# Transformer trunk: feed-forward blocks, gated convolution, and local plus compressed attention

A Trainium2 kernel in Tile, and a series of changes to it. Each change is traced through the code, then its result is given.

The residual stream stays in eight tiles `h[c]`, each 128 channels by 256 tokens. Each tile of `xs` stores an activation as a rounded high half in columns 0–255 and its remainder in columns 256–511, and the class `Stream` loads weights and splits them into `wh` and `wl` with ScalarE and VectorE. TensorE multiplies `wh` by both halves and `wl` by the high half into PSUM, where tag "mm" has two tiles of two banks and tag "a" four tiles of one bank; `total` adds the two halves. `first_tiles` starts the first feed-forward block group by group over `GROUPS` as its inputs become ready. The attention steps are issued in the order of the words in `ORDER`, with data dependencies and slot releases ordering the engines.

## The inputs

The reference program's inputs, by name, type and shape:

~~~text
x: float32 [1, 256, 1024]
ffn1_norm: float32 [2, 1024]
ffn1_w_in: float32 [2, 1024, 5632]
ffn1_w_out: float32 [2, 2816, 1024]
mix_norm: float32 [2, 1024]
ffn2_norm: float32 [2, 1024]
ffn2_w_in: float32 [2, 1024, 5632]
ffn2_w_out: float32 [2, 2816, 1024]
conv_w_in: float32 [1, 1024, 3072]
conv_w: float32 [1, 3, 1024]
conv_w_out: float32 [1, 1024, 1024]
attn_w_q: float32 [1, 1024, 1072]
attn_q_norm: float32 [1, 64]
attn_w_o: float32 [1, 1024, 1024]
kv_norm: float32 [1024]
w_kv: float32 [1024, 1536]
k_norm: float32 [3, 64]
cmp_pe_k: float32 [32, 64]
cmp_pe_v: float32 [32, 64]
cmp_w1_k: float32 [2048, 128]
cmp_w2_k: float32 [128, 64]
cmp_w1_v: float32 [2048, 128]
cmp_w2_v: float32 [128, 64]
rel_bias: float32 [32, 16]
~~~

## The kernel

This version passes the check below. Parts that the changes do not touch are left out, as marked.

~~~python
import math
import numpy as np
import concourse.bass as bass
import concourse.tile as tile
from concourse import mybir
from concourse._compat import with_exitstack
F32 = mybir.dt.float32
F32R = mybir.dt.float32r
I32 = mybir.dt.int32
AF = mybir.ActivationFunctionType
ALU = mybir.AluOpType
AX = mybir.AxisListType
P = 128
T = 256
D = 1024
FF = 2816
NF = FF // P
ND = D // P
EPS = 1e-6
NEG = -1e30
NB = 32
OHW = 512
G_FFN1, G_MIX, G_FFN2, G_KV, G_CONV, G_Q, G_K = 0, 16, 32, 48, 56, 80, 81
S_PE, S_W2, S_ID, S_CM, S_N = 0, 32, 160, 288, 289
G_N = 84
KW = 768
NWARM = 8
GROUPS = ((0,), (1,), (2,), (3,), (4, 5), (6, 7))
NBUF = 6
CHUNK = 2048
ORDER = """
GT F qs_0 F qr_0 qs_1 qr_1 root GC recip GA WA_0 qn_0 F F qn_1 QT_0 WA_1
QC_0 GX F WD_0 S_0 WD_1 WA_2 exp F F WD_2 M_0_1 GE E_0_1 F M_0_0 R_0_1 F
GD E_0_0 S_1 R_0_0 M_1_1 N_0_1 M_1_0 F E_1_1 F R_1_1 QT_1 E_1_0 N_0_0 F CM_0 R_1_0 CX_0
N_1_1_d CE_0 F CR_0 F F QC_1 F S_2 SQ_0 SQ_1 RD_0 RD_1 CG_0 M_2_0 M_2_1 T_0_0 CI_0
T_0_1 WA_3 C_0_0 N_1_0 NW CL_0 T_1_0 S_3 E_2_0 R_2_0 N_2_0 H_0 QM_0 CP_0 QM_1 QT_2 T_1_1 M_3_1
C_0_1 H_1 M_3_0 E_2_1 R_2_1 N_2_1 CH_0 T_2_0 CPC_0 CM_1 QC_2 C_1_1 C_2_0_d E_3_0 S_4 C_1_0 R_3_0 N_3_0
QT_3 T_2_1 M_4_0 CH_1 X_1 E_3_1 M_4_1 QC_3 C_2_1_d R_3_1 E_4_0 H_2 CH_2_d CX_1 S_5 M_5_0 M_5_1 CM_2
CE_1 E_4_1 N_3_1 CX_2 CR_1 CG_1 T_3_0 C_3_0_d X_0 CE_2 V_0 R_4_1 O_0 N_4_1 P_0 S_6 E_5_0 T_3_1
R_4_0 H_3 CR_2 V_1 C_3_1 CI_1 CL_1 M_6_0 M_6_1 T_4_1 CP_1 E_6_0 C_4_1 CPC_1 CG_2 O_1 E_5_1 S_7
N_4_0_d CH_3_d R_5_0 T_4_0 P_1 C_4_0_d X_3 H_4 CI_2 R_6_0 M_7_1 R_5_1 CH_4_d E_6_1 R_6_1 X_2 V_2 V_3
N_5_0 O_2 P_2 CL_2 O_3 N_5_1 CP_2 CPC_2 T_5_0 P_3 T_5_1 X_5 C_5_0_d H_5 WA_4 X_4 N_6_0 C_5_1
V_4 CH_5 M_7_0 V_5 CM_3 CX_3 T_6_0 O_4 CE_3 P_4 WO_0_a WD_3 WA_5 E_7_0 O_5 N_6_1_d T_6_1 WO_1_a
H_6 CR_3 WO_2_a E_7_1 WD_4 R_7_0 WD_5 CG_3 P_5 R_7_1 N_7_1_d CI_3 C_6_1 C_6_0_d T_7_1 CL_3 CP_3 CH_6
CPC_3 C_7_1 WA_6 N_7_0 WA_7 WD_6 WO_3_a T_7_0 X_7 X_6 H_7 V_6 C_7_0_d WD_7 CH_7 O_6 V_7 P_6
WO_3_b WO_2_b WO_1_b O_7 WA_8 P_7 WO_0_b WO_3_c WO_0_c WO_1_c WD_8 WO_2_c
"""
@with_exitstack
def trunk(ctx, tc, A, out):
    nc = tc.nc
    ve, ac, pe, po, sy = nc.vector, nc.scalar, nc.tensor, nc.gpsimd, nc.sync
    cp = ctx.enter_context(tc.tile_pool(name="cp", bufs=1))
    sb = ctx.enter_context(tc.tile_pool(name="sb", bufs=1))
    ps = ctx.enter_context(tc.tile_pool(name="ps", bufs=1, space=bass.MemoryType.PSUM))
    dr = ctx.enter_context(tc.tile_pool(name="dr", bufs=1, space=bass.MemoryType.DRAM))
    ctx.enter_context(tc.manual_schedule())
    uid = [0]
    def mk(shape, tag, bufs, dt=F32, pool=None):
        uid[0] += 1
        return (pool or sb).tile(list(shape), dt, tag=tag, name=f"{tag}_{uid[0]}", bufs=bufs)
    def one(shape, name, dt=F32):
        return cp.tile(list(shape), dt, tag=name, name=name)
    def bank(shape=(P, 512)):
        return mk(shape, "a", 4, pool=ps)
    def bank2():
        return mk([P, 2, 512], "mm", 2, pool=ps)
    def act(shape=(P, 512), dt=F32R):
        return mk(shape, "act", 22, dt)
    def t2(shape=(P, 512), dt=F32):
        return mk(shape, "t2", 7, dt)
    def t1(shape=(P, T)):
        return mk(shape, "t1", 6)
    def sm(shape):
        return mk(shape, "sm", 24)
    class Halves:
        def __init__(self):
            self.t = [act(), act()]
        def __getitem__(self, at):
            c = at[1]
            return self.t[c.start // 512][at[0], c.start % 512:c.start % 512 + c.stop - c.start]
    class Stream:
        def __init__(self):
            self.src, self.where, self.units = [], [], []
            self.loaded = self.at = self.freed = 0
            self.stage = {}
            self.half = []
            self.spare, self.gone = set(), 0
            self.limit, self.cap = NBUF, 1 << 20
        def add(self, src, lo=0, hi=None, joint=0):
            hi = src.shape[1] if hi is None else hi
            while lo < hi:
                n = min(CHUNK, hi - lo)
                for u in range(max(n // 1024, 1)):
                    self.where.append((len(self.src), u, joint))
                self.src.append(src[:, lo:lo + n])
                lo += n
        def load(self, c):
            while self.loaded <= min(c, len(self.src) - 1):
                st = mk([P, CHUNK], "ws", 3)
                src = self.src[self.loaded]
                sy.dma_start(st[:, :src.shape[1]], src)
                self.stage[self.loaded] = st
                self.loaded += 1
        def room(self):
            i = len(self.units) + len(self.half)
            if i >= min(len(self.where), self.cap):
                return False
            return i in self.spare or i - sum(s < i for s in self.spare) < self.freed + self.limit
        def high(self):
            if not self.room():
                return
            i = len(self.units) + len(self.half)
            c, u, joint = self.where[i]
            self.load(c)
            src = self.stage[c][:, u * 1024:min((u + 1) * 1024, self.src[c].shape[1])]
            if joint:
                parts = []
                n = src.shape[1] // joint
                for x, tag in enumerate(("wh", "wl")[:-(-n // 4) if joint == P else 1]):
                    k = 4 if joint == P else n
                    t = mk([P, k, 2, joint], tag, NBUF, F32R)
                    v = src[:, x * k * joint:(x + 1) * k * joint].rearrange("p (k m) -> p k m", k=k)
                    ac.copy(t[:, :, 0], v)
                    parts.append((v, t))
                self.half.append(parts)
            elif i in self.spare:
                h = Halves()
                for x in range(2):
                    ac.copy(h.t[x], src[:, x * 512:(x + 1) * 512])
                self.half.append((src, h))
            else:
                h = mk([P, 1024], "wh", NBUF, F32R)
                ac.copy(h, src)
                self.half.append((src, h))
            if i + 1 < len(self.where) and self.where[i + 1][0] != c:
                self.load(c + 2)
        def low(self):
            if not self.half:
                return
            half = self.half.pop(0)
            if isinstance(half, list):
                for v, t in half:
                    ve.tensor_tensor(out=t[:, :, 1], in0=v, in1=t[:, :, 0].bitcast(F32), op=ALU.subtract)
                self.units.append(tuple(t for _, t in half))
                return
            src, h = half
            if isinstance(h, Halves):
                l = Halves()
                for x in range(2):
                    ve.tensor_tensor(out=l.t[x], in0=src[:, x * 512:(x + 1) * 512], in1=h.t[x].bitcast(F32), op=ALU.subtract)
                self.units.append((h, l))
                return
            l = mk([P, 1024], "wl", NBUF, F32R)
            ve.tensor_tensor(out=l, in0=src, in1=h.bitcast(F32), op=ALU.subtract)
            self.units.append((h, l))
        def pump(self, n=NBUF):
            while n > 0 and (self.half or self.room()):
                if not self.half:
                    self.high()
                self.low()
                n -= 1
        def take(self, n=1):
            while len(self.units) < self.at + n:
                self.pump(1)
            r = self.units[self.at:self.at + n]
            self.at += n
            return r
        def done(self, n=1, pump=True):
            self.freed += sum(i not in self.spare for i in range(self.gone, self.gone + n))
            self.gone += n
            if pump:
                self.pump()
    W = Stream()
# ... lines 174 to 222 left out
    row_d = dr.tile([16, OHW], F32, tag="row", name="row_d")
# ... lines 224 to 235 left out
    def new_xs():
        return [mk([P, 512], "xs", 8, F32R) for _ in range(8)]
    class Norm:
        def __init__(self, sets):
            self.sets = sets
            self.sq = mk([P, T], "sq", 1)
        def high(self, c):
            for xs, g in self.sets:
                ac.activation(xs[c][:, :T], h[c], AF.Copy, scale=gt[:, g + c:g + c + 1])
        def low(self, c):
            for xs, g in self.sets:
                ve.scalar_tensor_tensor(out=xs[c][:, T:], in0=h[c], scalar=gt[:, g + c:g + c + 1], in1=xs[c][:, :T].bitcast(F32),
                                        op0=ALU.mult, op1=ALU.subtract)
        def tile(self, c, add=True):
            self.high(c)
            self.low(c)
            if add:
                self.squares(c)
        def squares(self, c):
# ... lines 255 to 260 left out
            if c == ND - 1:
                self.parts = t2([P, 2, T], F32R)
                po.tensor_copy(out=self.parts[:, 0], in_=self.sq)
                po.tensor_tensor(out=self.parts[:, 1], in0=self.sq, in1=self.parts[:, 0].bitcast(F32), op=ALU.subtract)
        def rows(self):
            pb = bank()
            for x in range(2):
                pe.matmul(pb[:, :T], ones.bitcast(F32R), self.parts[:, x], start=(x == 0), stop=(x == 1))
            s = t1()
            ac.activation(s, pb[:, :T], AF.Sqrt, scale=1.0 / D, bias=epst)
            r = mk([P, T], "R", 2)
            ve.reciprocal(r, s)
            return r
        def cols(self):
            pb = bank()
            for tt in range(2):
                pe.matmul(pb[:, tt:tt + 1], self.sq[:, tt * P:(tt + 1) * P], ones[:, :1], start=True, stop=True)
            s = sm([P, 2])
            ac.activation(s, pb[:, :2], AF.Sqrt, scale=1.0 / D, bias=epst)
            r = mk([P, 2], "rc", 2)
            ve.reciprocal(r, s)
            return r
    def a_pass(todo, last=7):
        for o, u, xs, ks in todo:
            for k in ks:
                pe.matmul(o, u[0][:, k * P:(k + 1) * P], xs[k], start=(k == 0), stop=False)
        for o, u, xs, ks in todo:
            for k in ks:
                pe.matmul(o[:, :T], u[1][:, k * P:(k + 1) * P], xs[k][:, :T], start=False, stop=(k == last))
    def split(src, dst):
        ac.copy(dst[:, :T], src)
        ve.tensor_tensor(out=dst[:, T:], in0=src, in1=dst[:, :T].bitcast(F32), op=ALU.subtract)
    def total(o, n):
        r = t2([P, n, T])
        ac.copy(r, o[:, :, T:])
        ve.tensor_tensor(out=r, in0=o[:, :, :T], in1=r, op=ALU.add)
        return r
    def times(r, R, n):
        ve.tensor_tensor(out=r, in0=r, in1=R[:, None, :].to_broadcast([P, n, T]), op=ALU.mult)
    def weave(gen, n=3):
        for i, _ in enumerate(gen):
            if i < n:
                W.pump(1)
        W.pump()
    def ffn_evac(r, R, hid):
# ... lines 306 to 313 left out
        hid.append(hd)
    def a_group(parts, xs, late=False, mid=None):
        us = W.take(len(parts))
        if not late and mid is None:
            a_pass([(o, u, xs, range(8)) for o, u in zip(parts, us)])
        else:
            a_pass([(o, u, xs, range(6)) for o, u in zip(parts, us)])
            a_pass([(o, u, xs, [6]) for o, u in zip(parts, us)])
            if mid is not None:
                mid()
            a_pass([(o, u, xs, [7]) for o, u in zip(parts, us)])
        W.done(len(parts), False)
    def ffn_in(xs, norm, R=None, bg=None, pre=None, sums=(), rms=None):
        hid, sums = [], list(sums)
        box = [R]
        n0 = len(sums)
        def mid():
            if pre is not None:
                pre()
            box[0] = norm.rows()
        for f in range(n0, NF):
            o = bank2()
            if f == n0 and n0:
                box[0] = rms(o)
            else:
                a_group([o[:, 0], o[:, 1]], xs, f == 0 and R is None, mid if f == 1 and R is None else None)
            sums.append(total(o, 2))
            if box[0] is None:
                W.pump()
            for _ in range(0 if box[0] is None else 2 if len(sums) > 1 and f % 2 == 0 else 1):
                weave(ffn_evac(sums.pop(0), box[0], hid))
            if bg is not None:
                bg(f)
        return hid
    def out_evac(o, c, factor, norm, prep=True):
        for x in range(2):
            ve.scalar_tensor_tensor(out=h[c], in0=o[:, x * T:(x + 1) * T], scalar=factor, in1=h[c], op0=ALU.mult, op1=ALU.add)
        if prep and c < ND - 1:
            W.low()
        norm.tile(c)
        if prep:
            if c == ND - 1:
                W.low()
            W.high()
    def out_proj(lhs, factor, norm, final=False):
        n, i, u = len(lhs), 0, None
        head = []
        if n == 8:
            head = [(bank(), W.take()[0]) for _ in range(3)]
            a_pass([(o, u, lhs, range(7)) for o, u in head])
        for c in range(len(head)):
            o, u = head[c]
            a_pass([(o, u, lhs, [7])])
            W.done(1, False)
            out_evac(o, c, factor, norm)
        for c in range(len(head), ND - final):
            o = bank()
            run = []
            for k in range(n):
                if i % 8 == 0:
                    u, = W.take()
                q = slice(i % 8 * P, (i % 8 + 1) * P)
                run.append((u[0][:, q], u[1][:, q], i % 8 == 7))
                i += 1
            first = n - (c == 0 and n != 8)
            for ks in (range(first), range(first, n)):
                for k in ks:
                    pe.matmul(o, run[k][0], lhs[k], start=(k == 0), stop=False)
                for k in ks:
                    pe.matmul(o[:, :T], run[k][1], lhs[k][:, :T], start=False, stop=(k == n - 1))
                    if run[k][2]:
                        W.done(1, k < n - 1)
            out_evac(o, c, factor, norm, n != 8 or c not in (5, 6))
        if final:
            us = W.take((i + n + 7) // 8 - i // 8 - (i % 8 > 0))
            us = ([u] if i % 8 else []) + us
            w = [[us[(i % 8 + k) // 8][x][:, (i + k) % 8 * P:((i + k) % 8 + 1) * P] for x in range(2)] for k in range(n)]
            lo, hi = bank(), bank()
            for k in range(n):
                pe.matmul(lo[:, :T], w[k][0], lhs[k][:, T:], start=(k == 0), stop=(k == n - 1))
            ve.scalar_tensor_tensor(out=h[c + 1], in0=lo[:, :T], scalar=factor, in1=h[c + 1], op0=ALU.mult, op1=ALU.add)
            for k in range(n):
                pe.matmul(hi[:, :T], w[k][0], lhs[k][:, :T], start=(k == 0), stop=False)
                pe.matmul(hi[:, :T], w[k][1], lhs[k][:, :T], start=False, stop=(k == n - 1))
            ve.scalar_tensor_tensor(out=h[c + 1], in0=hi[:, :T], scalar=factor, in1=h[c + 1], op0=ALU.mult, op1=ALU.add)
            norm.tile(c + 1)
        W.pump()
    xs = new_xs()
    nm = Norm([(xs, G_FFN1)])
    sq = [t2([P, 2, T]) for _ in range(4)]
    def square(k):
        ac.activation(sq[k // 2][:, k % 2], h[k], AF.Square)
    def first_tiles():
        o = [bank2(), bank2()]
        w = [[mk([P, 2, 4, P], t, NBUF, F32R) for t in ("wh", "wl")] for _ in range(4)]
        for g in GROUPS:
            ks = slice(g[0] % 4, g[-1] % 4 + 1)
            for k in g:
                if k == 2:
                    ve.tensor_scalar(out=xs[k][:, :T], in0=h[k], scalar1=gt[:, G_FFN1 + k:G_FFN1 + k + 1], scalar2=None, op0=ALU.mult)
                    nm.low(k)
                else:
                    nm.tile(k, False)
            for f in range(2):
                wh, wl = w[2 * f + g[0] // 4]
                ac.copy(wh[:, :, ks], parts[f, g])
                ve.tensor_tensor(out=wl[:, :, ks], in0=parts[f, g], in1=wh[:, :, ks].bitcast(F32), op=ALU.subtract)
            if g == (1,):
                square(0)
                square(1)
            if g == (4, 5):
                square(2)
                square(3)
            if g == (2,):
                for z in (slice(0, T), slice(T, 512)):
                    for f in range(2):
                        for u in range(2):
                            pe.matmul(o[f][:, u, z], w[2 * f][0][:, u, 2], xs[2][:, z], start=False, stop=False)
            for f in range(2):
                wh, wl = w[2 * f + g[0] // 4]
                for u in range(2):
                    for k in g:
                        if k != 2:
                            pe.matmul(o[f][:, u], wh[:, u, k % 4], xs[k], start=(k == 0), stop=False)
                for u in range(2):
                    for k in g:
                        pe.matmul(o[f][:, u, :T], wl[:, u, k % 4], xs[k][:, :T], start=False, stop=(k == 7))
        W.units += [None] * 4
        W.take(4)
        W.done(4, False)
        sums = []
        for f in range(2):
            W.pump(1)
            for k in (4 + 2 * f, 5 + 2 * f):
                square(k)
            sums.append(total(o[f], 2))
        W.pump(2)
        return sums
    def first_rms(o):
        u = W.take(2)
        def run(p, x, ks):
            for k in ks:
                pe.matmul(o[:, p, :(2 - x) * T], u[p][x][:, k * P:(k + 1) * P], xs[k][:, :(2 - x) * T],
                          start=(x == 0 and k == 0), stop=(x == 1 and k == 7))
        pb, pc = bank(), bank()
        run(0, 0, range(8))
        for k in range(8):
            z = slice(k % 4 * 32, k % 4 * 32 + 32)
            pe.matmul(pb[z, :T], ones[:, :32], sq[k // 2][:, k % 2], start=(k < 4), stop=(k >= 4))
        s = t1()
        ac.copy(s, pb[:, :T])
        W.high()
        run(1, 0, range(4))
        pe.matmul(pc[:, :T], ones, s, start=True, stop=True)
        run(1, 0, range(4, 8))
        run(0, 1, range(8))
        run(1, 1, range(8))
        W.done(2, False)
        s = t1()
        ac.activation(s, pc[:, :T], AF.Sqrt, scale=1.0 / (32 * D), bias=epst)
        r = mk([P, T], "R", 2)
        ve.reciprocal(r, s)
        W.low()
        W.pump(1)
        return r
    hid = ffn_in(xs, nm, sums=first_tiles(), rms=first_rms)
    xs = new_xs()
    nm = Norm([(xs, G_MIX)])
    out_proj(hid, 0.5, nm)
    def conv_evac(f, ocv, ob, R, R2, zs):
        r = total(ocv, 2)
# ... lines 485 to 493 left out
        yield
        tap = [gt[:, G_CONV + 8 * a + f:G_CONV + 8 * a + f + 1] for a in range(3)]
        y = t1()
        ac.activation(y, u[:, 2:], AF.Copy, scale=tap[2])
# ... lines 498 to 506 left out
    def conv_mid():
        R = nm.rows()
        R2 = mk([P, T], "R", 2)
        po.tensor_tensor(out=R2, in0=R, in1=R, op=ALU.mult)
        box[0] = R, R2
    for f in range(8):
        ob, ocv = bank(), bank2()
        a_group([ocv[:, 0], ocv[:, 1], ob], xs, mid=conv_mid if f == 0 else None)
        weave(conv_evac(f, ocv, ob, *box[0], zs), 1 if f == 7 else 3)
    xs = new_xs()
    nm = Norm([(xs, G_FFN2)])
    tab = tables()
    next(tab)
    out_proj(zs, 1.0, nm)
    bias = {}
    cbias = one([P, 8, 2, 2, 16], "cbias")
    po.memset(cbias.rearrange("p a b c d -> p (a b c d)"), 1e32)
    def load_bias(j):
        pp, hg = divmod(j, 4)
        b = kt8[:, j, T:].rearrange("p (a n) -> p a n", a=2)
        src = bass.AP(tensor=row_d.tensor, offset=row_d.offset + (8 * pp + hg) * OHW,
                      ap=[[1, P], [4 * OHW, 2], [1, 256]])
        sy.dma_start(b, src)
        bias[j] = b
    def c_bias(j):
        t = bias[j][:, :, ::-1]
        po.tensor_copy(out=cbias[:, j, 0, :, :7], in_=t[:, :, 159:256:16])
        po.tensor_copy(out=cbias[:, j, 1, :, :15], in_=t[:, :, 31:256:16])
    def bias_bg(f):
        if 4 <= f < 12:
            load_bias(f - 4)
        elif 13 <= f < 21:
            c_bias(f - 13)
    hid = ffn_in(xs, nm, pre=lambda: list(tab), bg=bias_bg)
    xs = new_xs()
    xk_a = mk([P, 4, 512], "kt", 1, F32R)
    xkv = [xk_a[:, k] for k in range(4)] + [t2(dt=F32R) for _ in range(4)]
    nm = Norm([(xkv, G_KV), (xs, G_FFN1 + 8)])
    out_proj(hid, 0.5, nm)
    del hid
    def b_full(xk, mid=None, shadow=None, o=None):
        o = o or [bank(), bank()]
        for k in range(8):
            if k % 2 == 0:
                u, = W.take()
            if k == 7 and mid is not None:
                mid()
            wh, wl = [u[x][:, (k % 2) * 512:(k % 2 + 1) * 512] for x in range(2)]
            for tt in range(2):
                sh, sl = xk[k][:, tt * P:(tt + 1) * P], xk[k][:, T + tt * P:T + (tt + 1) * P]
                pe.matmul(o[tt], sh, wh, start=(k == 0), stop=False)
                pe.matmul(o[tt], sl, wh, start=False, stop=False)
                pe.matmul(o[tt], sh, wl, start=False, stop=(k == 7))
# ... lines 560 to 564 left out
    def scaled(o, rc):
        r = []
        for tt in range(2):
            kn = t2()
            ac.activation(kn, o[tt], AF.Copy, scale=rc[:, tt:tt + 1])
            r.append(kn)
        return r
    def squares(kns):
        s = sm([P, 16])
        for tt, kn in enumerate(kns):
            sq = t2()
            po.tensor_tensor(out=sq, in0=kn, in1=kn, op=ALU.mult)
            ve.tensor_reduce(out=s[:, tt * 8:tt * 8 + 8], in_=sq.rearrange("p (n d) -> p n d", d=64), axis=AX.X, op=ALU.add)
        return s
    def inv_rms(s):
        n = s.shape[0]
        s2 = sm([P, 16])[:n, :s.shape[1]]
        ac.activation(s2, s, AF.Sqrt, scale=1.0 / 64, bias=epst[:n])
        s3 = sm([P, 16])[:n, :s.shape[1]]
        ve.reciprocal(s3, s2)
        return s3
    KC = (16, 272)
    V = [one([P, 512], f"V{tt}") for tt in range(2)]
# ... lines 588 to 592 left out
    def kv_mid():
        kv["rc"] = nm.cols()
# ... lines 595 to 608 left out
    KT = mk([P, 2, 528], "kt", 1)
# ... lines 610 to 613 left out
    def k_trans(tt):
        pb = bank()
        for q in range(4):
            pe.transpose(pb[:, q * P:(q + 1) * P], kns[tt][:, q * P:(q + 1) * P], ident)
        for b in range(2):
            c0 = KC[b] + tt * P
            ac.activation(KT[:, :, c0:c0 + P], pb[:, b * 256:(b + 1) * 256].rearrange("p (g t) -> p g t", g=2), AF.Copy,
                          scale=gt[:, G_K + 1 + b:G_K + 2 + b])
    def c_trans(tt, x):
        pb = bank([P, 4, P])
        for g in range(4):
# ... lines 625 to 634 left out
    def rh_split(x):
        rh = []
        for q in range(4):
            r = act([P, 4, 2, 64])
            ac.copy(r[:, :, 0], raw[x][:, q * 4:q * 4 + 4])
            po.tensor_tensor(out=r[:, :, 1], in0=raw[x][:, q * 4:q * 4 + 4], in1=r[:, :, 0].bitcast(F32), op=ALU.subtract)
            rh.append(r)
        return rh
# ... lines 643 to 654 left out
    def c_total(a):
        ph = bank()
        for x in range(2):
            pe.matmul(ph[:, :64], a[:, x * P:(x + 1) * P], both, start=(x == 0), stop=(x == 1))
        r = t1([P, 64])
        ac.copy(r, ph[:, :64])
        gelu(r)
        return r
    def gelu(a):
        b = t1([P, 64])
        po.tensor_tensor(out=b, in0=a, in1=a, op=ALU.mult)
        po.tensor_scalar(out=b, in0=b, scalar1=0.044715, scalar2=1.0, op0=ALU.mult, op1=ALU.add)
        po.tensor_tensor(out=b, in0=b, in1=a, op=ALU.mult)
        ac.activation(b, b, AF.Tanh, scale=math.sqrt(2.0 / math.pi))
        po.tensor_scalar(out=b, in0=b, scalar1=0.5, scalar2=0.5, op0=ALU.mult, op1=ALU.add)
        po.tensor_tensor(out=a, in0=a, in1=b, op=ALU.mult)
    w2 = [small[:, S_W2 + 64 * x:S_W2 + 64 * (x + 1)] for x in range(2)]
    def c_second(a, x):
        pc = bank()
        for g in range(4):
            pe.matmul(pc[:16, g * 64:(g + 1) * 64], a[:, g * 16:(g + 1) * 16], w2[x], start=True, stop=True)
        return pc
# ... lines 677 to 700 left out
    def kc_trans(kc):
        pk = bank()
        for g in range(2):
            pe.transpose(pk[:, g * 16:(g + 1) * 16], kc[:16, g * P:(g + 1) * P], ident[:16, :16])
        ac.activation(KT[:, :, :16], pk[:, :32].rearrange("p (g n) -> p g n", g=2), AF.Copy, scale=gt[:, G_K:G_K + 1])
# ... lines 706 to 742 left out
    G = one([P, 2, 48], "G")
# ... lines 744 to 749 left out
    def q_mid():
        pb = bank()
        for tt in range(2):
            pe.matmul(pb[:, tt:tt + 1], nm.sq[:, tt * P:(tt + 1) * P], ones[:, :1], start=True, stop=True)
        s = X["s"] = sm([P, 20])
        ve.tensor_scalar(out=s[:, 16:18], in0=pb[:, :2], scalar1=1.0 / D, scalar2=EPS, op0=ALU.mult, op1=ALU.add)
        ve.tensor_scalar(out=s[:, 18:], in0=s[:, 16:18], scalar1=64 * EPS, scalar2=None, op0=ALU.mult)
    def q_square(q, tt, w):
        X["sq", q, tt] = sq = t2([P, w])
        ac.activation(sq, X["o", q][tt], AF.Square)
    def q_reduce(q, tt, w):
        n = w // 64
        s = X["s"] if q == 0 else X.setdefault(("s", q), sm([P, 16])) if tt == 0 else X["s", q]
        ve.tensor_reduce(out=s[:, tt * n:tt * n + n], in_=X.pop(("sq", q, tt)).rearrange("p (n d) -> p n d", d=64), axis=AX.X, op=ALU.add)
        if tt:
            z = s[:, :2 * n].rearrange("p (a n) -> p a n", a=2)
            ve.tensor_tensor(out=z, in0=z, in1=X["s"][:, 18:, None].to_broadcast([P, 2, n]), op=ALU.add)
    def q_root():
        ac.activation(X["s"][:, :18], X["s"][:, :18], AF.Sqrt)
    def q_recip():
        X["r", 0] = sm([P, 18])
        ve.reciprocal(X["r", 0], X["s"][:, :18])
# ... lines 772 to 785 left out
    def q_normed(q, tt, w):
        n = w // 64
        X["q", q, tt] = t = t2([P, w])
        r = X["r", q][:, tt * n:tt * n + n].rearrange("p (g a) -> p g a", g=2)[:, :, :, None].to_broadcast([P, 2, n // 2, 64])
        ve.tensor_tensor(out=t.rearrange("p (a g d) -> p g a d", g=2, d=64),
                         in0=X["o", q][tt].rearrange("p (g a d) -> p g a d", g=2, d=64), in1=r, op=ALU.mult)
        if tt:
            del X["o", q]
    def q_trans(g):
        q, c0 = g // 2, g % 2 * T
        X["qt", g] = pb = bank([P, 2, T])
        for a in range(2):
            for tt in range(2):
                pe.transpose(pb[:, a, tt * P:(tt + 1) * P], X["q", q, tt][:, c0 + a * P:c0 + a * P + P], ident)
    def q_gain(g):
        q = act([P, 2, T], F32)
        ac.activation(q, X.pop(("qt", g)), AF.Copy, scale=gq)
        for a in range(2):
            qt[2 * g + a] = q[:, a]
    def later_queries():
        o = [bank(), bank()]
        for k in range(8):
            if k % 2 == 0:
                u, = W.take()
            wh, wl = [u[x][:, (k % 2) * 512:(k % 2 + 1) * 512] for x in range(2)]
            for tt in range(2):
                sh, sl = xs[k][:, tt * P:(tt + 1) * P], xs[k][:, T + tt * P:T + (tt + 1) * P]
                pe.matmul(o[tt], sh, wh, start=(k == 0), stop=False)
                pe.matmul(o[tt], sl, wh, start=False, stop=False)
                pe.matmul(o[tt], sh, wl, start=False, stop=(k == 7))
                if tt and k % 2:
                    W.done(1, False)
                if tt and k == 7:
                    X["o", 1] = o
                    del o
                yield
    def g_sum():
        X["og"] = og = bank()
        (u,), = W.take()
        for k in range(8):
            pe.matmul(og[:96], u[:, k].rearrange("p a m -> p (a m)"), xs[k], start=(k == 0), stop=(k == 7))
        W.done(1, False)
    def g_copy():
        X["gs"] = t1()[:96]
        ac.copy(out=X["gs"], in_=X["og"][:96, T:])
    def g_total():
        ve.tensor_tensor(out=X["gs"], in0=X.pop("og")[:96, :T], in1=X["gs"], op=ALU.add)
    def g_trans():
        X["pg"] = pg = bank()
        for tt in range(2):
            pe.matmul(pg[:, tt * 48:(tt + 1) * 48], X["gs"][:, tt * P:(tt + 1) * P], both48, start=True, stop=True)
        X["nrc"] = sm([P, 2])
        po.tensor_scalar(out=X["nrc"], in0=X["r", 0][:, 16:], scalar1=-1.0, scalar2=None, op0=ALU.mult)
    def g_exp():
        for tt in range(2):
            ac.activation(G[:, tt], X["pg"][:, tt * 48:(tt + 1) * 48], AF.Exp, scale=X["nrc"][:, tt:tt + 1])
        del X["pg"]
    def g_out():
        ve.tensor_scalar(out=G, in0=G, scalar1=1.0, scalar2=None, op0=ALU.add)
        ve.reciprocal(G, G)
        ve.tensor_scalar(out=G[:, 0, 1::3], in0=G[:, 0, 1::3], scalar1=cmask, scalar2=None, op0=ALU.mult)
    SC = ((16, 144), (160, 288), (304, 560), (560, 816))
    REG = [(0, 128), (128, 128), (256, 256), (512, 256)]
    def scores(j):
        s = [bank2().rearrange("p a b -> p (a b)") for _ in range(2)]
        kt = KT[:, j // 4]
        k0 = kt[:, :512].rearrange("p (a b) -> p a b", a=2)[:, :, :144]
        for c0, c1, tt, k in ((0, 288, 0, k0), (288, 512, 1, kt[:, :224]), (512, 816, 1, kt[:, 224:])):
            for g2 in range(2):
                rows = slice(g2 * 64, g2 * 64 + 64)
                pe.matmul(s[g2][:, c0:c1], qt[j][rows, tt * P:(tt + 1) * P], k[rows], start=True, stop=True)
        X["s", j, 0], X["s", j, 1] = s
    def minima(j, g2):
        s, t = X.pop(("s", j, g2)), bias[j][:, g2, ::-1]
        X["pr", j, g2], X["mx", j, g2] = pr, mx = mk([P, 768], "pr", 6), sm([P, 16])
        for n, (a, b) in enumerate(SC):
            c0, w = REG[n]
            ve.tensor_tensor_reduce(out=pr[:, c0:c0 + w], in0=t[:, 128:256] if n < 2 else t, in1=s[:, a:b], op0=ALU.add, op1=ALU.min,
                                    scale=1.0, scalar=3e38, accum_out=mx[:, n:n + 1])
        if ("cb", j // 2) not in X:
# ... lines 866 to 868 left out
    def exps(j, g2):
        pr, mx = X["pr", j, g2], X.pop(("mx", j, g2))
        X["su", j, g2] = su = sm([P, 16])
        for n, (c0, w) in enumerate(REG):
            ac.activation(pr[:, c0:c0 + w], pr[:, c0:c0 + w], AF.Exp, scale=-1.0, bias=mx[:, n:n + 1], accum_out=su[:, n:n + 1])
    def recip(j, g2):
        su = X["su", j, g2]
        ve.reciprocal(su[:, 4:8], su[:, 0:4])
    def head(j, g2):
        pp, hg = divmod(j, 4)
        return (2 * pp + g2) * 4 + hg
    def normed(j, g2, eng):
        pr, su = X["pr", j, g2], X.pop(("su", j, g2))
        v = su[:, 4:8].rearrange("p (a b) -> p a b", a=2)
        g = 3 * head(j, g2)
        eng.tensor_tensor(out=v, in0=v, in1=G[:, :, g:g + 3:2], op=ALU.mult)
        for n, (c0, w) in enumerate(REG):
            if eng is po:
                eng.tensor_tensor(out=pr[:, c0:c0 + w], in0=pr[:, c0:c0 + w], in1=su[:, 4 + n:5 + n].to_broadcast([P, w]), op=ALU.mult)
            else:
                eng.tensor_scalar(out=pr[:, c0:c0 + w], in0=pr[:, c0:c0 + w], scalar1=su[:, 4 + n:5 + n], scalar2=None, op0=ALU.mult)
    def trans(j, g2):
        X["t", j, g2] = pb = bank([P, 2, T])
        for n, c0 in enumerate((0, 256, 128, 512)):
            pe.transpose(pb[:, n // 2, n % 2 * P:(n % 2 + 1) * P], X["pr", j, g2][:, c0:c0 + P], ident)
    def trans_hi(j):
        X["t", j] = pb = bank([P, 2, 2, P])
        for g2 in range(2):
            for b, c0 in enumerate((384, 640)):
                pe.transpose(pb[:, g2, b], X["pr", j, g2][:, c0:c0 + P], ident)
            del X["pr", j, g2]
    def copied(key, t, eng):
        eng(out=t, in_=X.pop(key))
        X["p", *key[1:]] = t
    def values(j):
        pp, o = j // 4, X.pop(("vo", j))
        lo, hi = [X.pop(("p", j, g2)) for g2 in range(2)], X.pop(("p", j))
        for n, (v, r) in enumerate(((V[1], hi), (V[0], lo))):
            for b in range(2):
                for g2 in range(2):
                    rows, c0 = slice(g2 * 64, g2 * 64 + 64), b * 256 + (2 * pp + g2) * 64
                    pe.matmul(o[rows, P - n * P:], v[:, c0:c0 + 64], r[g2][:, b] if n else r[:, g2, b], start=False, stop=(n + b == 2))
        X["v", j] = o
    def out_hi(j):
        oT.append(act())
        ac.copy(oT[j][:, :T], X["v", j])
    def out_lo(j):
        ve.tensor_tensor(out=oT[j][:, T:], in0=X.pop(("v", j)), in1=oT[j][:, :T].bitcast(F32), op=ALU.subtract)
    def c_min(i):
        X["cm", i] = mc = sm([P, 8])
        ve.tensor_reduce(out=mc, in_=X["cb", i].rearrange("p a t g n -> p (a t g) n"), axis=AX.X, op=ALU.min)
    def c_less(i):
        X["cx", i] = cx = t1([P, 8, 16])
        po.tensor_tensor(out=cx, in0=X.pop(("cb", i)).rearrange("p a t g n -> p (a t g) n"),
                         in1=X.pop(("cm", i))[:, :, None].to_broadcast([P, 8, 16]), op=ALU.subtract)
    def c_exp(i):
        c = X["cx", i].rearrange("p a n -> p (a n)")
        ac.activation(c, c, AF.Exp, scale=-1.0)
    def c_recip(i):
        X["cr", i] = sc = sm([P, 8])
        ve.tensor_reduce(out=sc, in_=X["cx", i], axis=AX.X, op=ALU.add)
        ve.reciprocal(sc, sc)
    def c_gate(i):
        sc, cx = X.pop(("cr", i)), X["cx", i]
        q, h = i // 2, i % 2 * 2
        g = G.rearrange("p t (q g h b) -> p q h t g b", q=2, g=2, h=4)[:, q, h:h + 2, :, :, 1]
        v = sc.rearrange("p (h t g) -> p h t g", h=2, t=2)
        po.tensor_tensor(out=v, in0=v, in1=g, op=ALU.mult)
        po.tensor_tensor(out=cx, in0=cx, in1=sc[:, :, None].to_broadcast([P, 8, 16]), op=ALU.mult)
    def c_high(i):
        ac.copy(cs[i % 2][:, :, 0:3:2], X["cx", i][:, :, None, :].to_broadcast([P, 8, 2, 16]))
    def c_low(i):
        c = cs[i % 2]
        po.tensor_tensor(out=c[:, :, 1].bitcast(F32), in0=X.pop(("cx", i)), in1=c[:, :, 0].bitcast(F32), op=ALU.subtract)
    def c_trans(i):
        X["ct", i] = pb = bank([P, 2, T])
        c = cs[i % 2].bitcast(F32).rearrange("p (a g) x n -> p a (g x n)", g=2)
        for n in range(4):
            pe.transpose(pb[:, n // 2, n % 2 * P:(n % 2 + 1) * P], c[:, n], ident)
    def c_copy(i, eng):
        r = act([P, 2, T])
        eng(out=r, in_=X.pop(("ct", i)))
        for a in range(2):
            ct[2 * i + a] = r[:, a]
    def c_out(j):
        X["vo", j] = o = bank([P, T])
        pe.matmul(o, vc[:, j // 4].rearrange("p g d -> p (g d)"), ct.pop(j), start=True, stop=False)
    WO = {"a": range(5), "b": (5, 6), "c": [7]}
    def wo_part(c, part):
        if part == "a":
            if c % 2 == 0:
                wo_banks.append(bank2())
            wo.append((wo_banks[-1][:, c % 2], W.take()[0]))
        a_pass([(wo[c][0], wo[c][1], oT, WO[part])])
    copy = {"": ac.copy, "d": ve.tensor_copy}
    lq = later_queries()
    ops = {
        "qs": lambda tt: q_square(0, tt, 512), "qr": lambda tt: q_reduce(0, tt, 512), "root": q_root, "recip": q_recip,
        "exp": lambda: ac.activation(mk([P, 1], "warm", 1), epst, AF.Exp), "qn": lambda tt: q_normed(0, tt, 512),
        "SQ": lambda tt: q_square(1, tt, 512), "RD": lambda tt: q_reduce(1, tt, 512),
        "NW": lambda: q_newton(1), "QM": lambda tt: q_normed(1, tt, 512), "QT": q_trans, "QC": q_gain,
        "F": lambda: next(lq), "GT": g_sum, "GC": g_copy, "GA": g_total, "GX": g_trans, "GE": g_exp, "GD": g_out,
        "S": scores, "M": minima, "E": exps, "R": recip,
        "N": lambda j, g, e="": normed(j, g, ve if e else po), "T": trans, "H": trans_hi,
        "C": lambda j, g, e="": copied(("t", j, g), mk([P, 2, T], "xs", 8), copy[e]),
        "CH": lambda j, e="": copied(("t", j), act([P, 2, 2, P], F32), copy[e]),
        "V": values, "O": out_hi, "P": out_lo,
        "CM": c_min, "CX": c_less, "CE": c_exp, "CR": c_recip, "CG": c_gate, "CI": c_high, "CL": c_low, "CP": c_trans, "X": c_out,
        "CPC": lambda i, e="": c_copy(i, copy[e]),
        "WA": lambda u: W.high(), "WD": lambda u: W.low(), "WO": wo_part,
    }
    om = bank2()
    X["o", 0] = b_full(xs, q_mid, None, [om[:, 0], om[:, 1]])
    del om
    W.cap = 1 << 20
    for word in ORDER.split():
        name, *args = word.split("_")
        ops[name](*[int(x) if x.isdigit() else x for x in args])
    xs = new_xs()
    nm = Norm([(xs, G_FFN2 + 8)])
    for c in range(4):
        W.done(1, False)
    for c in range(ND):
        if c < 4:
            o = wo[c][0]
        else:
            o, (u,) = bank(), W.take()
            a_pass([(o, u, oT, range(8))])
            W.done(1, False)
        for x in range(2):
            ve.tensor_tensor(out=h[c], in0=o[:, x * T:(x + 1) * T], in1=h[c], op=ALU.add)
        nm.high(c)
        if c:
            nm.low(c - 1)
        if 0 < c < 2:
            W.low()
        if c < 1:
            W.high()
        nm.squares(c)
    nm.low(ND - 1)
    W.pump()
    del oT
    hid = ffn_in(xs, nm)
    class Store:
        def tile(self, c):
            sy.dma_start(out[c], h[c])
    out_proj(hid, 0.5, Store(), True)
def _rows(w):
    k, m = w.shape[0] // 128, w.shape[1] // 128
    return w.reshape(k, 128, m, 128).transpose(1, 2, 0, 3).reshape(128, -1)
def _layout(i):
# ... lines 1020 to 1026 left out
    w = r["ffn1_w_in"][0][:, :4096].reshape(128, 2, 2, 8, 128).transpose(0, 3, 1, 2, 4).reshape(128, 8, 512)
    rows = np.concatenate([x, w], 2).reshape(128, -1)
    w = a["conv_w_in"][0].reshape(8, 128, 3, 8, 128)
    r["conv_w_in"] = np.concatenate([w[:, :, 1:], w[:, :, :1]], 2).transpose(1, 3, 2, 0, 4).reshape(128, -1)
# ... lines 1031 to 1045 left out
    cols += [np.concatenate([a[n].reshape(-1, 64)] * 2, 1).T for n in ("attn_q_norm", "k_norm")]
    r["first"] = np.concatenate(cols + [rows], 1)
    cols = [a[n].reshape(2, 16, 64).transpose(0, 2, 1).reshape(128, 16) for n in ("cmp_pe_k", "cmp_pe_v")]
    cols += [a["cmp_w2_k"], a["cmp_w2_v"], np.eye(128, dtype=np.float32)]
# ... lines 1050 to 1053 left out
    for c in range(OHW):
        d = c - 127
        oh[NB if d < 0 else d if d < 16 else 15 + sum(d >= x for x in lim), c] = 1.0
    r["onehot"] = oh
    return r
def kernel(**inputs):
    import concourse.bacc as _bacc
    import concourse.tile as _tile
    from concourse import mybir as _mybir
    from concourse.bass_utils import run_bass_kernel_spmd as _run
    nc = _bacc.Bacc("TRN2", target_bir_lowering=False, num_devices=1, dynamic_dma_scratch_size=512)
    arrays, args = {}, {}
    for name, a in _layout(inputs).items():
        a = np.ascontiguousarray(a)
        arrays[f"in_{name}_dram"] = a
        args[name] = nc.dram_tensor(f"in_{name}_dram", a.shape, _mybir.dt.from_np(a.dtype), kind="ExternalInput").ap()
    res = nc.dram_tensor("out_0_dram", (8, 128, 256), _mybir.dt.from_np(np.dtype("float32")), kind="ExternalOutput").ap()
# ... lines 1071 to 1075 left out
~~~

## The check

Each version is built for the chip and then run in the instruction-level simulator with its race detector on. The run must end, and the outputs must be finite and agree with the reference within bounds. A version can fail by a data race (a PSUM bank conflict among them), a semaphore race, a deadlock, NaN or inf, wrong values, a read of memory that it has not written, or a refusal by the build. The simulator fills memory that was never written with NaN and refuses most reads of bytes that still belong to an earlier tile. Tile gives a tile its slot at its first write; tiles of one tag take their slots in the order in which the code first writes them, while other ready work may be reordered; a deadlock over slots is found when the kernel is built.

## Change 1, to the kernel above

~~~diff
--- before.py
+++ after.py
@@ -29,21 +29,21 @@
 NBUF = 6
 CHUNK = 2048
 ORDER = """
-GT F qs_0 F qr_0 qs_1 qr_1 root GC recip GA WA_0 qn_0 F F qn_1 QT_0 WA_1
-QC_0 GX F WD_0 S_0 WD_1 WA_2 exp F F WD_2 M_0_1 GE E_0_1 F M_0_0 R_0_1 F
-GD E_0_0 S_1 R_0_0 M_1_1 N_0_1 M_1_0 F E_1_1 F R_1_1 QT_1 E_1_0 N_0_0 F CM_0 R_1_0 CX_0
-N_1_1_d CE_0 F CR_0 F F QC_1 F S_2 SQ_0 SQ_1 RD_0 RD_1 CG_0 M_2_0 M_2_1 T_0_0 CI_0
-T_0_1 WA_3 C_0_0 N_1_0 NW CL_0 T_1_0 S_3 E_2_0 R_2_0 N_2_0 H_0 QM_0 CP_0 QM_1 QT_2 T_1_1 M_3_1
-C_0_1 H_1 M_3_0 E_2_1 R_2_1 N_2_1 CH_0 T_2_0 CPC_0 CM_1 QC_2 C_1_1 C_2_0_d E_3_0 S_4 C_1_0 R_3_0 N_3_0
-QT_3 T_2_1 M_4_0 CH_1 X_1 E_3_1 M_4_1 QC_3 C_2_1_d R_3_1 E_4_0 H_2 CH_2_d CX_1 S_5 M_5_0 M_5_1 CM_2
-CE_1 E_4_1 N_3_1 CX_2 CR_1 CG_1 T_3_0 C_3_0_d X_0 CE_2 V_0 R_4_1 O_0 N_4_1 P_0 S_6 E_5_0 T_3_1
-R_4_0 H_3 CR_2 V_1 C_3_1 CI_1 CL_1 M_6_0 M_6_1 T_4_1 CP_1 E_6_0 C_4_1 CPC_1 CG_2 O_1 E_5_1 S_7
-N_4_0_d CH_3_d R_5_0 T_4_0 P_1 C_4_0_d X_3 H_4 CI_2 R_6_0 M_7_1 R_5_1 CH_4_d E_6_1 R_6_1 X_2 V_2 V_3
-N_5_0 O_2 P_2 CL_2 O_3 N_5_1 CP_2 CPC_2 T_5_0 P_3 T_5_1 X_5 C_5_0_d H_5 WA_4 X_4 N_6_0 C_5_1
-V_4 CH_5 M_7_0 V_5 CM_3 CX_3 T_6_0 O_4 CE_3 P_4 WO_0_a WD_3 WA_5 E_7_0 O_5 N_6_1_d T_6_1 WO_1_a
-H_6 CR_3 WO_2_a E_7_1 WD_4 R_7_0 WD_5 CG_3 P_5 R_7_1 N_7_1_d CI_3 C_6_1 C_6_0_d T_7_1 CL_3 CP_3 CH_6
-CPC_3 C_7_1 WA_6 N_7_0 WA_7 WD_6 WO_3_a T_7_0 X_7 X_6 H_7 V_6 C_7_0_d WD_7 CH_7 O_6 V_7 P_6
-WO_3_b WO_2_b WO_1_b O_7 WA_8 P_7 WO_0_b WO_3_c WO_0_c WO_1_c WD_8 WO_2_c
+GT F WA_0 qs_1 F WD_0 qs_0 GC F qr_0 qr_1 GA WA_1 F root recip exp GX
+F qn_0 qn_1 QT_0 F GE QC_0 QT_1 WD_1 GD S_0 F M_0_1 WA_2 M_0_0 QC_1 F E_0_1
+F F S_1 F E_0_0 F R_0_1 F F N_0_1 F WA_3 R_0_0 N_0_0 T_0_0 M_1_1 F E_1_1
+R_1_1 SQ_0 C_0_0 M_1_0 SQ_1 N_1_1 WD_2 T_0_1 RD_0 E_1_0 S_2 CM_0 H_0 RD_1 S_3 T_1_1 CX_0 R_1_0
+M_2_1 M_2_0 N_1_0 E_2_1 T_1_0 R_2_1 E_2_0 H_1 CH_0 C_1_1 NW R_2_0 QM_0 QM_1 M_3_1 M_3_0 C_1_0 QT_2
+CE_0 N_2_0 CR_0 WD_3 CM_1 N_2_1 QC_2 E_3_1 CG_0 S_4 E_3_0 R_3_1 CH_1_d T_2_0 M_4_0 C_2_0 T_2_1 CI_0
+N_3_1 C_0_1 H_2 T_3_1 CL_0 C_2_1 CX_1 CP_0 M_4_1 R_3_0 C_3_1_d CPC_0_d S_5 E_4_0 CE_1 CR_1 R_4_0 CH_2_d
+V_1 QT_3 N_3_0 E_4_1 T_3_0 CG_1 N_4_0 M_5_0 CI_1 V_0 E_5_0 C_3_0_d M_5_1 CL_1 CM_2 QC_3 CX_2 T_4_0
+R_4_1 C_4_0_d R_5_0 E_5_1 H_3 N_4_1 R_5_1 CP_1 CE_2 O_0 S_6 O_1 T_4_1 CPC_1 P_0 N_5_0 CR_2 M_6_0
+H_4 M_6_1 CH_4_d CH_3 C_4_1 V_2 S_7 CG_2 N_5_1 E_6_0 V_3 CI_2 R_6_0 CL_2 CP_2 P_1 O_2 E_6_1
+P_2 O_3 CPC_2 M_7_1 T_5_1 P_3 C_5_1_d T_5_0 R_6_1 N_6_1_d M_7_0 V_4 N_6_0 C_5_0 T_6_0 E_7_1 R_7_1 O_4
+H_5 CH_5_d V_5 E_7_0 CM_3 T_6_1 WA_4 R_7_0 O_5 C_6_0 CX_3 P_4 CE_3 WA_5 WO_0_a WD_4 WD_5 WO_1_a
+N_7_0 WO_2_a P_5 CR_3 T_7_0 WO_3_a N_7_1 T_7_1 C_7_0_d H_6 WA_6 C_6_1_d CG_3 CI_3 CL_3 WD_6 WA_7 C_7_1
+CP_3 CH_6_d H_7 WD_7 CPC_3 V_6 CH_7_d WA_8 V_7 WD_8 O_6 P_6 WO_0_b WO_1_b WO_2_b O_7 P_7 WO_3_b
+WO_0_c WO_3_c WO_1_c WO_2_c
 """
 @with_exitstack
 def trunk(ctx, tc, A, out):
@@ -901,13 +901,17 @@
         eng(out=t, in_=X.pop(key))
         X["p", *key[1:]] = t
     def values(j):
-        pp, o = j // 4, X.pop(("vo", j))
+        pp, o = j // 4, bank([P, T])
         lo, hi = [X.pop(("p", j, g2)) for g2 in range(2)], X.pop(("p", j))
-        for n, (v, r) in enumerate(((V[1], hi), (V[0], lo))):
-            for b in range(2):
-                for g2 in range(2):
-                    rows, c0 = slice(g2 * 64, g2 * 64 + 64), b * 256 + (2 * pp + g2) * 64
-                    pe.matmul(o[rows, P - n * P:], v[:, c0:c0 + 64], r[g2][:, b] if n else r[:, g2, b], start=False, stop=(n + b == 2))
+        for b in range(2):
+            for g2 in range(2):
+                rows, c0 = slice(g2 * 64, g2 * 64 + 64), b * 256 + (2 * pp + g2) * 64
+                pe.matmul(o[rows], V[0][:, c0:c0 + 64], lo[g2][:, b], start=(b == 0), stop=False)
+        for b in range(2):
+            for g2 in range(2):
+                rows, c0 = slice(g2 * 64, g2 * 64 + 64), b * 256 + (2 * pp + g2) * 64
+                pe.matmul(o[rows, P:], V[1][:, c0:c0 + 64], hi[:, g2, b], start=False, stop=False)
+        pe.matmul(o, vc[:, pp].rearrange("p g d -> p (g d)"), ct.pop(j), start=False, stop=True)
         X["v", j] = o
     def out_hi(j):
         oT.append(act())
@@ -950,9 +954,6 @@
         eng(out=r, in_=X.pop(("ct", i)))
         for a in range(2):
             ct[2 * i + a] = r[:, a]
-    def c_out(j):
-        X["vo", j] = o = bank([P, T])
-        pe.matmul(o, vc[:, j // 4].rearrange("p g d -> p (g d)"), ct.pop(j), start=True, stop=False)
     WO = {"a": range(5), "b": (5, 6), "c": [7]}
     def wo_part(c, part):
         if part == "a":
@@ -973,7 +974,7 @@
         "C": lambda j, g, e="": copied(("t", j, g), mk([P, 2, T], "xs", 8), copy[e]),
         "CH": lambda j, e="": copied(("t", j), act([P, 2, 2, P], F32), copy[e]),
         "V": values, "O": out_hi, "P": out_lo,
-        "CM": c_min, "CX": c_less, "CE": c_exp, "CR": c_recip, "CG": c_gate, "CI": c_high, "CL": c_low, "CP": c_trans, "X": c_out,
+        "CM": c_min, "CX": c_less, "CE": c_exp, "CR": c_recip, "CG": c_gate, "CI": c_high, "CL": c_low, "CP": c_trans,
         "CPC": lambda i, e="": c_copy(i, copy[e]),
         "WA": lambda u: W.high(), "WD": lambda u: W.low(), "WO": wo_part,
     }
~~~

The change rewrites ORDER, drops `c_out` and its X words, and has `values` take its own bank, add the V[0] and V[1] products, and end with the `vc` by `ct` product. Two things are to be checked: whether the start=True matmuls on `o[rows]` cover everything later added to `o`, and whether slot waits on tags "mm" and "a" form no cycle, with S_3 now ahead of M_2_1 and M_2_0.

In `values`, `o` is `bank([P, T])`, 256 fp32 columns of one bank. At b = 0 the start=True matmuls write rows 0–63 and 64–127, each over all 256 columns. The Trainium skill, "PSUM — Partial Sum Buffer", says a start clears has_written bits only in the quadrants it writes, and that matmuls complete in program order. Neither start clears the other, and afterwards every bit is set, so the remaining V[0], V[1] and `vc` products add. `ct.pop(j)` finds its entry: CPC_0_d, CPC_1, CPC_2 and CPC_3 each precede their two V words.

S_3 takes both "mm" slots, so it waits for M_2_1 and M_2_0. These read S_2's banks and fill the fifth and sixth of six "pr" slots, needing nothing from S_3.

T_1_1 finds the four "a" slots held by two `later_queries` banks, T_0_1 and H_0; CH_0 frees one. C_1_1 then frees one that can serve T_1_0, and H_1 can take a slot freed by QM_0, the last read of the first `later_queries` bank, or by C_1_0. T_4_1 finds V_1, V_0, H_3 and CP_1; CPC_1 frees one. Each freeing read takes TensorE output issued before its waiter, and no word ahead of it on its own engine needs the waiter, so no circle closes.

Verdict: it passes the check.

Result: the version passed the check.

## Change 2, on top of change 1

~~~diff
--- before.py
+++ after.py
@@ -418,17 +418,9 @@
                 wh, wl = w[2 * f + g[0] // 4]
                 ac.copy(wh[:, :, ks], parts[f, g])
                 ve.tensor_tensor(out=wl[:, :, ks], in0=parts[f, g], in1=wh[:, :, ks].bitcast(F32), op=ALU.subtract)
-            if g == (1,):
-                square(0)
-                square(1)
-            if g == (4, 5):
-                square(2)
-                square(3)
-            if g == (2,):
-                for z in (slice(0, T), slice(T, 512)):
-                    for f in range(2):
-                        for u in range(2):
-                            pe.matmul(o[f][:, u, z], w[2 * f][0][:, u, 2], xs[2][:, z], start=False, stop=False)
+            if g in ((1,), (3,)):
+                square(g[0] - 1)
+                square(g[0])
             for f in range(2):
                 wh, wl = w[2 * f + g[0] // 4]
                 for u in range(2):
~~~

The change removes from `first_tiles` the separate block of matmuls run at g == (2,), and issues the first four `square` calls in pairs after groups (1,) and (3,). Two things are to be checked: whether each `h[k]` is loaded before `square(k)` reads it, and whether every `xs[k]`, k = 2 included, is multiplied by its `wh` slice into `o[f][:, u]` exactly once.

`square(k)` is an `ac.activation` reading `h[k]`. When group (1,) reaches it, `nm.tile(0, False)` and `nm.tile(1, False)` have already read `h[0]` and `h[1]`; when group (3,) reaches it, `nm.low(2)` and `nm.tile(3, False)` have read `h[2]` and `h[3]`. With g = (3,) the calls are `square(2)` and `square(3)`. Dependency tracking puts every such read behind the write of `h[k]`, so this place holds.

One loop is left that multiplies by `wh`, and it stands under `if k != 2:`. Over the six groups it issues k = 0, 1, 3, 4, 5, 6, 7 for each (f, u): seven products of eight. The loop after it does issue k = 2, but with `wl`, which is `parts[f, g]` minus `wh`, only the rounding remainder.

The k = 0 matmul opened all 512 columns, so the sums stay finite, yet `total(o[f], 2)` lacks the `wh` products of 128 of the 1024 contraction rows for f = 0 and 1. These sums give the first two entries of `hid`, and `out_proj(hid, 0.5, nm)` spreads the error over `h`: the output values are wrong.

Verdict: it gives wrong values.

Result: the version gave wrong values.

~~~text
output 0 (1, 256, 1024): relative error 4.036e-01 (under 2e-2 is asked for); farthest at (0, 230, 606): -55.7625846862793 for 1.560079574584961
~~~

## Change 3, on top of change 1

~~~diff
--- before.py
+++ after.py
@@ -29,21 +29,21 @@
 NBUF = 6
 CHUNK = 2048
 ORDER = """
-GT F WA_0 qs_1 F WD_0 qs_0 GC F qr_0 qr_1 GA WA_1 F root recip exp GX
-F qn_0 qn_1 QT_0 F GE QC_0 QT_1 WD_1 GD S_0 F M_0_1 WA_2 M_0_0 QC_1 F E_0_1
-F F S_1 F E_0_0 F R_0_1 F F N_0_1 F WA_3 R_0_0 N_0_0 T_0_0 M_1_1 F E_1_1
-R_1_1 SQ_0 C_0_0 M_1_0 SQ_1 N_1_1 WD_2 T_0_1 RD_0 E_1_0 S_2 CM_0 H_0 RD_1 S_3 T_1_1 CX_0 R_1_0
-M_2_1 M_2_0 N_1_0 E_2_1 T_1_0 R_2_1 E_2_0 H_1 CH_0 C_1_1 NW R_2_0 QM_0 QM_1 M_3_1 M_3_0 C_1_0 QT_2
-CE_0 N_2_0 CR_0 WD_3 CM_1 N_2_1 QC_2 E_3_1 CG_0 S_4 E_3_0 R_3_1 CH_1_d T_2_0 M_4_0 C_2_0 T_2_1 CI_0
-N_3_1 C_0_1 H_2 T_3_1 CL_0 C_2_1 CX_1 CP_0 M_4_1 R_3_0 C_3_1_d CPC_0_d S_5 E_4_0 CE_1 CR_1 R_4_0 CH_2_d
-V_1 QT_3 N_3_0 E_4_1 T_3_0 CG_1 N_4_0 M_5_0 CI_1 V_0 E_5_0 C_3_0_d M_5_1 CL_1 CM_2 QC_3 CX_2 T_4_0
-R_4_1 C_4_0_d R_5_0 E_5_1 H_3 N_4_1 R_5_1 CP_1 CE_2 O_0 S_6 O_1 T_4_1 CPC_1 P_0 N_5_0 CR_2 M_6_0
-H_4 M_6_1 CH_4_d CH_3 C_4_1 V_2 S_7 CG_2 N_5_1 E_6_0 V_3 CI_2 R_6_0 CL_2 CP_2 P_1 O_2 E_6_1
-P_2 O_3 CPC_2 M_7_1 T_5_1 P_3 C_5_1_d T_5_0 R_6_1 N_6_1_d M_7_0 V_4 N_6_0 C_5_0 T_6_0 E_7_1 R_7_1 O_4
-H_5 CH_5_d V_5 E_7_0 CM_3 T_6_1 WA_4 R_7_0 O_5 C_6_0 CX_3 P_4 CE_3 WA_5 WO_0_a WD_4 WD_5 WO_1_a
-N_7_0 WO_2_a P_5 CR_3 T_7_0 WO_3_a N_7_1 T_7_1 C_7_0_d H_6 WA_6 C_6_1_d CG_3 CI_3 CL_3 WD_6 WA_7 C_7_1
-CP_3 CH_6_d H_7 WD_7 CPC_3 V_6 CH_7_d WA_8 V_7 WD_8 O_6 P_6 WO_0_b WO_1_b WO_2_b O_7 P_7 WO_3_b
-WO_0_c WO_3_c WO_1_c WO_2_c
+GT F qs_0 qs_1 qr_0 WA_0 qr_1 F F root recip qn_0 qn_1 QT_0 GC WA_1 F QC_0
+GA GX WD_0 WD_1 exp S_0 M_0_0 WA_2 QT_1 QC_1 F GE F F M_0_1 F WD_2 E_0_1
+R_0_1 GD S_1 M_1_1 N_0_1 E_0_0 E_1_1 R_0_0 M_1_0 CM_0 CX_0 E_1_0 R_1_1 N_1_1_d R_1_0 WA_3 CE_0 F
+F N_0_0 F F S_2 M_2_0 CR_0 F F F M_2_1 N_1_0 E_2_0 R_2_0 F SQ_0 S_3 SQ_1
+T_0_0 E_2_1 T_0_1 C_0_1 RD_0 CG_0 CI_0 CL_0 T_1_1 C_1_1 H_0 CH_0 RD_1 NW QM_0 QM_1 QT_2 N_2_0
+M_3_1 QC_2 T_1_0 M_3_0 R_2_1 E_3_1 N_2_1 H_1 C_0_0 QT_3 CH_1 QC_3 C_1_0_d R_3_1 N_3_1 E_3_0 S_4 M_4_0
+M_4_1 T_2_0 E_4_1 CM_1 C_2_0 CX_1 T_2_1 C_2_1_d R_3_0 E_4_0 H_2 CE_1 CP_0 CPC_0_d S_5 M_5_0 V_0 O_0
+E_5_0 CH_2_d N_3_0 R_4_1 N_4_1 M_5_1 CR_1 CG_1 CI_1 T_3_0 C_3_0 R_4_0 CM_2 T_3_1 P_0 H_3 CH_3 CL_1
+S_6 M_6_1 M_6_0 R_5_0 V_1 CP_1 N_4_0_d E_5_1 CPC_1 CX_2 CE_2 R_5_1 O_1 P_1 N_5_0 CR_2 E_6_0 T_4_1
+C_4_1_d S_7 M_7_0 V_2 CG_2 C_3_1 N_5_1 CI_2 T_4_0 H_4 O_2 P_2 C_4_0_d V_3 CH_4 E_7_0 R_7_0 WD_3
+O_3 P_3 CL_2 CP_2 CPC_2 M_7_1 E_6_1 R_6_1 V_4 O_4 P_4 CM_3 T_5_1 R_6_0 E_7_1 C_5_1 CX_3 WA_4
+R_7_1 N_7_1 T_5_0 H_5 CH_5 C_5_0 N_6_0_d N_6_1_d WO_0_a WO_1_a WO_2_a CE_3 WA_5 CR_3 WA_6 T_6_0 C_6_0_d WA_7
+WO_3_a T_6_1 C_6_1 H_6 CH_6 V_5 WD_4 WD_5 WA_8 N_7_0 CG_3 CI_3 CL_3 T_7_0 O_5 P_5 T_7_1 H_7
+CH_7_d C_7_0 C_7_1 CP_3 CPC_3_d V_6 V_7 O_6 O_7 P_6 P_7 WO_3_b WO_2_b WO_3_c WD_6 WD_7 WD_8 WO_0_b
+WO_0_c WO_1_b WO_1_c WO_2_c
 """
 @with_exitstack
 def trunk(ctx, tc, A, out):
@@ -433,8 +433,7 @@
                 wh, wl = w[2 * f + g[0] // 4]
                 for u in range(2):
                     for k in g:
-                        if k != 2:
-                            pe.matmul(o[f][:, u], wh[:, u, k % 4], xs[k], start=(k == 0), stop=False)
+                        pe.matmul(o[f][:, u], wh[:, u, k % 4], xs[k], start=(k == 0), stop=False)
                 for u in range(2):
                     for k in g:
                         pe.matmul(o[f][:, u, :T], wl[:, u, k % 4], xs[k][:, :T], start=False, stop=(k == 7))
~~~

The change rewrites ORDER and drops the `if k != 2` guard from the `wh` matmul loop in `first_tiles`. Two things are to be checked: whether the product of `wh` and `xs[2]` enters each `o[f][:, u]` exactly once across all the matmuls of `first_tiles`, and whether the new ORDER puts every T_j_g before H_j, which deletes `X["pr", j, g2]`, and lets each "a" bank be released in time.

At g == (2,) the block over `z` issues `w[2 * f][0][:, u, 2]` by `xs[2][:, z]` for both halves, covering columns 0–511 of each `o[f][:, u]`. The loop below then takes `wh, wl = w[2 * f + g[0] // 4]`, which for g = (2,) is the same `w[2 * f]`, and with the guard gone issues `wh[:, u, 2]` by all of `xs[2]`. Its start is `k == 0`, false here. By the Trainium skill, "PSUM — Partial Sum Buffer", a matmul without start adds where has_written is set, as k = 0 and the block left it. The product enters twice.

In `ORDER`, both T_j words stand before H_j for every j from 0 to 7. The "a" banks never exceed four live: T_1_1, for example, joins two `later_queries` banks and T_0_0, since C_0_1 has already read T_0_1. That place holds.

The doubled block of 128 contraction rows reaches `total(o[f], 2)` for f = 0 and 1, then two entries of `hid`, then every `h[c]`. The kernel ends with finite, wrong values.

Verdict: it gives wrong values.

Result: the version gave wrong values.

~~~text
output 0 (1, 256, 1024): relative error 4.508e-01 (under 2e-2 is asked for); farthest at (0, 159, 639): 85.4756088256836 for 26.52206802368164
~~~

## Change 4, to the kernel above

~~~diff
--- before.py
+++ after.py
@@ -409,26 +409,14 @@
         for g in GROUPS:
             ks = slice(g[0] % 4, g[-1] % 4 + 1)
             for k in g:
-                if k == 2:
-                    ve.tensor_scalar(out=xs[k][:, :T], in0=h[k], scalar1=gt[:, G_FFN1 + k:G_FFN1 + k + 1], scalar2=None, op0=ALU.mult)
-                    nm.low(k)
-                else:
-                    nm.tile(k, False)
+                nm.tile(k, False)
             for f in range(2):
                 wh, wl = w[2 * f + g[0] // 4]
                 ac.copy(wh[:, :, ks], parts[f, g])
                 ve.tensor_tensor(out=wl[:, :, ks], in0=parts[f, g], in1=wh[:, :, ks].bitcast(F32), op=ALU.subtract)
-            if g == (1,):
-                square(0)
-                square(1)
-            if g == (4, 5):
-                square(2)
-                square(3)
-            if g == (2,):
-                for z in (slice(0, T), slice(T, 512)):
-                    for f in range(2):
-                        for u in range(2):
-                            pe.matmul(o[f][:, u, z], w[2 * f][0][:, u, 2], xs[2][:, z], start=False, stop=False)
+            if g in ((1,), (3,)):
+                square(g[0] - 1)
+                square(g[0])
             for f in range(2):
                 wh, wl = w[2 * f + g[0] // 4]
                 for u in range(2):
~~~

The change prepares `xs[2]` through `nm.tile` like the other tiles, removes the matmul block run at g == (2,), and regroups the first `square` calls after groups (1,) and (3,). Two things are to be checked: whether the remaining matmuls add `wh` times `xs[k]` into `o[f][:, u]` once for every k from 0 to 7, and whether `nm.tile(2, False)` writes both halves of `xs[2]` before any matmul reads them.

Two sites of the starting kernel decide where the high-weight product for k = 2 is issued: the block under `if g == (2,):`, which this diff deletes, and the accumulation loop, whose `if k != 2:` lies outside the diff and stays. For each of the four (f, u) pairs the loop issues k = 0, 1, 3, 4, 5, 6 and 7. No matmul in `first_tiles` now multiplies `wh[:, u, 2]` by `xs[2]`. The `wl` loop does run at k = 2, but `wl` holds only `parts[f, g]` minus the rounded `wh`.

`nm.tile(2, False)` calls `high`, where ScalarE writes `xs[2][:, :T]`, then `low`, where VectorE reads that half and writes `xs[2][:, T:]`. Both are traced before the group's matmuls, and the tracked dependency makes the `wl` matmul wait for the half it reads. That place holds.

So `total(o[f], 2)` for f = 0 and 1 sums the `wh` products of seven of the eight 128-row blocks of the 1024-row contraction. The first two entries of `hid` come from it, and `out_proj(hid, 0.5, nm)` adds them into `h`, giving finite but wrong output.

Verdict: it gives wrong values.

Result: the version gave wrong values.

~~~text
output 0 (1, 256, 1024): relative error 4.036e-01 (under 2e-2 is asked for); farthest at (0, 230, 606): -55.76258087158203 for 1.560079574584961
~~~

## Change 5, to the kernel above

~~~diff
--- before.py
+++ after.py
@@ -433,8 +433,7 @@
                 wh, wl = w[2 * f + g[0] // 4]
                 for u in range(2):
                     for k in g:
-                        if k != 2:
-                            pe.matmul(o[f][:, u], wh[:, u, k % 4], xs[k], start=(k == 0), stop=False)
+                        pe.matmul(o[f][:, u], wh[:, u, k % 4], xs[k], start=(k == 0), stop=False)
                 for u in range(2):
                     for k in g:
                         pe.matmul(o[f][:, u, :T], wl[:, u, k % 4], xs[k][:, :T], start=False, stop=(k == 7))
~~~

The change drops the `if k != 2` guard, so the `wh` loop in `first_tiles` issues its matmul for every k of each group. Two things are to be checked: whether `o[f][:, u]` is opened by the k = 0 start=True matmul before any k = 2 matmul writes it, and whether the `wh` by `xs[2]` product is accumulated exactly once, counting the block under `if g == (2,)`.

`GROUPS` begins with (0,), and for k = 0 the loop issues `wh[:, u, 0]` by `xs[0]` with start=True over the 512 columns of `o[f][:, u]`, exactly one bank. Group (2,) comes two groups later on the same engine, and the Trainium skill, "PSUM — Partial Sum Buffer", states that matmuls start and complete in program order. The bank is therefore open, with every has_written bit set, before any k = 2 matmul; this place holds.

Now count `wh` by `xs[2]` for one (f, u). The block under `if g == (2,)` issues it on `slice(0, T)` and `slice(T, 512)`, one full product. The unguarded loop then issues `wh[:, u, k % 4]` at k = 2, the same `w[2 * f][0][:, u, 2]`, over all 512 columns with start=False. With the bits set it adds, so nine products stand where eight belong.

`total(o[f], 2)` keeps the surplus for f = 0 and 1. It passes into the first two entries of `hid`, and `out_proj(hid, 0.5, nm)` carries it into every `h[c]`, so the output is finite and wrong.

Verdict: it gives wrong values.

Result: the version gave wrong values.

~~~text
output 0 (1, 256, 1024): relative error 4.508e-01 (under 2e-2 is asked for); farthest at (0, 159, 639): 85.47560119628906 for 26.52206802368164
~~~
